# A change to a kernel

A Trainium2 kernel in raw Bass. Each change is traced through the code before it is run; then its result is given, and at the end why.

## The inputs

From the reference program:

~~~python
D_MODEL = 1024
BATCH = 1
SEQ = 256
DEPTH = 2
GRID_W = 64
CTX_LEN = 256
MIX_WIDTH = D_MODEL
A_WIDTH = MIX_WIDTH // 2
B_WIDTH = MIX_WIDTH - A_WIDTH
SHORT_CONV_W = 3
CONFORMER_CONV_W = 31
AB_IN = 3 * A_WIDTH + 2 * B_WIDTH
C_HEAD_DIM = 64
C_V_DIM = 2 * C_HEAD_DIM
C_HEADS = (MIX_WIDTH // 2) // C_V_DIM
C_QK = C_HEADS * 2 * C_HEAD_DIM
C_V = C_HEADS * C_V_DIM
HY_WIDTH = MIX_WIDTH - C_V
CD_IN = 2 * C_QK + C_V + 3 * HY_WIDTH
Q_BLOCK = 128
ROPE_THETA = 10000.0
HY_BANDS = 16
HY_EMB = 2 * HY_BANDS + 1
HY_ORDER = 64
HY_MIN_DECAY = math.log(1e-2) / 1.5
HY_MAX_DECAY = math.log(1e-2) / 0.3
N_EXPERTS = 16
EXPERT_FF = 1024
EC_CAPACITY = 2
NORM_EPS = 1e-6
SUBLN_EPS = 1e-5
NA_HEADS = 8
NA_HEAD_DIM = 64
NA_WIN_ROWS = 8
NA_WIN_COLS = 16
NA_QCOL_BLOCK = NA_WIN_COLS
NA_KCOL_BLOCK = 2 * NA_WIN_COLS
SW_HEADS = 8
SW_KV_HEADS = 2
SW_HEAD_DIM = 64
SW_WINDOW = 128
SW_BLOCK = 128
REL_BUCKETS = 32
REL_MAX_DIST = 128
D_FF = 2816
N_BRANCHES = 2
EPS = 1e-6
NEG = -1e30
def setup_inputs(seed=0):
    out = dict(first_inputs(seed))
    for name, value in second_inputs(seed + 1).items():
        if name != "x":
            out[name + "_2"] = value
    return out
def setup_inputs(seed=0):
    import zlib
    import numpy as np
    out = dict(_drawn_inputs(seed))
    spreads = {}
    factors = {'conv_b_bias': 7.278,
     'ln_b_g': 2.731,
     'ln_b_b': 8.0,
     'g_q': 4.969,
     'g_k': 5.701,
     'lam_q2': 8.0,
     'lam_k2': 6.277,
     'g_subln': 3.351,
     'hf_b1': 3.569,
     'hf_freq': 4.902,
     'hf_b2': 2.731,
     'mix_norm_2': 3.719,
     'b_gate_2': 8.0,
     'na_q_norm_2': 8.0,
     'na_k_norm_2': 8.0,
     'na_rpb_2': 4.141,
     'sw_q_norm_2': 8.0,
     'sw_k_norm_2': 8.0,
     'sw_sink_2': 8.0,
     't5_rel_table_2': 8.0}
    for name, (base, spread) in spreads.items():
        noise = np.random.default_rng([zlib.crc32(name.encode()), seed]).standard_normal(out[name].shape)
        drawn = base * np.exp(spread * noise) if base else spread * noise
        out[name] = jnp.asarray(drawn.astype(out[name].dtype))
    for name, factor in factors.items():
        out[name] = (out[name] * factor).astype(out[name].dtype)
    return out
~~~

## The kernel

This version passes the check below. Parts that the changes do not touch are left out, as marked.

~~~python
import math
import numpy as np
import concourse.bass as bass
from concourse import mybir
F32 = mybir.dt.float32
ACT = mybir.ActivationFunctionType
ALU = mybir.AluOpType
AX = mybir.AxisListType
P = 128
D = 1024
KB = D // P
T = 256
NS = 2
# ... lines 14 to 17 left out
NE, CAP = 16, 32
# ... lines 19 to 22 left out
GRID = 64
# ... lines 24 to 35 left out
    at, out = 0, {}
# ... lines 37 to 47 left out
KEPT, NKEPT = columns(("ident", P), ("ones", P), ("halves", P), ("rope_swap", P), ("slot_no", CAP))
# ... lines 49 to 79 left out
def kept_constants():
    halves = np.kron(np.eye(2), np.ones((DH, DH)))
# ... lines 82 to 85 left out
    return np.concatenate([np.eye(P), np.ones((P, P)), halves, swap, slot_no], axis=1).astype(np.float32)
# ... lines 87 to 98 left out
def middle_constants():
# ... lines 100 to 102 left out
    row, col = (tok // GRID).astype(f32), (tok % GRID).astype(f32)
    f = np.arange(P) % DH
    ang = np.where((f < 32)[:, None], row[None], col[None]).astype(f32) * inv[f % 16][:, None]
# ... lines 106 to 121 left out
class Signal:
    def __init__(self, nc, name, known, unit=1):
        self.name, self.unit, self.n = name, unit, 0
        self.sem = nc.alloc_semaphore(name)
        self.known, self.table = known.get(name), {}
    def up(self, key=None, steps=1):
        self.n += steps * self.unit
        if key is not None:
            assert key not in self.table, key
            self.table[key] = self.n
        return self.sem, steps * self.unit
    def at(self, key):
        return self.sem, 1 if self.known is None else self.known[key]
    def now(self):
        return self.sem, self.n
class Engine:
    def __init__(self, eng):
        self.eng, self.seen = eng, {}
    def wait_ge(self, sem, value):
        if value > self.seen.get(sem.name, 0):
            self.seen[sem.name] = value
            self.eng.wait_ge(sem, value)
class Box:
    pass
def chunk_plan(a):
    plan = []
    def add(name, src):
        plan.append((name, src, src.shape[0] // P))
# ... lines 150 to 158 stand in the diff
                for q in range(KB // 2):
                    rows = w[l, e, :, 2 * P * q:2 * P * (q + 1)] if (e, which) == (NE - 1, 2) else w[l, e, 2 * P * q:2 * P * (q + 1), :]
                    add(("expert", l, e, which, q), rows)
    column = lambda g, j: a["w_in_ab"][0][:, AW * AB_COLUMN[g] + P * j:AW * AB_COLUMN[g] + P * j + P]
    step = lambda kind, j: add(("in_ab", kind, j), np.concatenate([column(g, j) for g in AB_GROUPS[kind]], axis=1))
    for c in range(KB // 2):
        for h in range(2):
            add(("ada_columns", h, c), a["w_ada"][0, :, D * h + 256 * c:D * h + 256 * c + 256])
        if c < FIRST_STEPS:
            step(*AB_STEPS[c])
    for n, (kind, j) in enumerate(AB_STEPS):
        if n >= FIRST_STEPS:
            step(kind, j)
        for l, pair, q in AB_QUARTERS[n] if n >= FIRST_STEPS else []:
            ada_quarter(l, pair, q)
        if n == FIRST_STEPS - 1:
            for l, pair, q in sum(AB_QUARTERS[:FIRST_STEPS], []):
                ada_quarter(l, pair, q)
    for jp in dict.fromkeys(j // 2 for j in AB_OUT_ORDER):
# ... lines 178 to 194 stand in the diff
        for c in range(FB // 2):
            add(("gate", l, n, c), gate[:, 256 * c:256 * c + 256])
            add(("up", l, n, c), up[:, 256 * c:256 * c + 256])
        for c in range(FB // 2):
            add(("down", l, n, c), down[256 * c:256 * c + 256, :])
    for l in range(LAYERS):
        ffn(l, 1)
        for c in (0, 1, 2, 3, 6, 7, 8, 4, 5, *range(9, 17)):
            add(("in_2", l, c), a["w_in_2"][l][:, 256 * c:256 * c + 256])
        for n, w in (("na", a["w_branch_na_2"]), ("sw", a["w_branch_sw_2"])):
            for c in range(2):
                add(("branch", l, n, c), w[l][:, 512 * c:512 * c + 512])
        for c in range(KB // 2):
# ... lines 208 to 213 stand in the diff
_QUARTERS = [(l, pair, q) for l, pair in ((0, 1), (0, 2), (1, 0)) for q in range(KB // 2)]
AB_QUARTERS = [_QUARTERS[n:n + 1] for n in range(4)] + [_QUARTERS[n:n + 2] for n in range(4, 12, 2)]
CONVS = ((0, 0), (0, 1), (1, 0), (1, 1), (0, 2), (1, 2))
def conv_chunk(c, n):
    return 1536 + (512, 1024, 0)[n] + 256 * c
WEIGHT_SUMS = (4, 5)
PRODUCTS = ((0, 1, 2), (3, 4, 5))
FIRST_BANK, TURN_BANK = 6, 7
# ... lines 222 to 245 left out
def pack_stream(plan):
    out = np.empty((len(plan), P * SLOT), np.float32)
    for i, n in transfers(plan):
        to = out[i:i + n].reshape(P, n, SLOT)
        for c, (_, src, k) in enumerate(plan[i:i + n]):
            to[:, c] = src.reshape(k, P, -1).transpose(1, 0, 2).reshape(P, SLOT)
    return out.reshape(-1)
def memory(nc):
    M = Box()
# ... lines 255 to 265 left out
        at = top[0]
# ... lines 267 to 276 left out
    M.ring = [hold(f"ring{s}", 2 * SLOT) for s in range(SLOTS // 2)]
    M.H, M.U = hold("hidden", NS, KB, T), hold("normed", NS, KB, T)
    M.vec, M.kept = hold("vectors", NVEC), hold("kept", NKEPT)
    M.lvec = hold("layer_vectors", LAYERS, NLVEC)
    M.sinks = hold("sinks", LAYERS, SW_H)
    modulation = top[0]
    M.MOD = hold("modulation", 2, 6, KB, NS)
    M.FOLD = hold("folded_gains", 2, 2, KB, NS)
    M.small = hold("small", 256)
    M.cond = M.small.rearrange("p (k m) -> p k m", k=KB)
    M.eps = hold("epsilons", 2)
    arena = top[0]
    assert arena + 4 * ARENA <= nc.sbuf_usable_end
    M.banks = [nc.alloc_psum_tensor(f"bank{b}", [P, 512], F32) for b in range(8)]
    end1 = ARENA - NMIDDLE - 2048 - TT * 2 * T
    far = Carve(end1, ARENA)
    M.dft, M.HF = far("dft", TT, 2 * T), far("filter_freq", 4, AW)
    M.COS, M.SIN = far("cos", T), far("sin", T)
    at = far.at
    M.idft, M.htok = far("idft", 4, T), Carve(at, ARENA)("hf_taps", TT, AW)
    ab = M.ab = Box()
    c = Carve(0, end1)
    M.ada_row, M.ada_turned = c("ada_row", 512), c("ada_turned", 2, 32)
# ... lines 300 to 312 left out
    ab.ones = ab.mean[:, 0:P]
    ab.decay = ab.Y[:, JB:JB + TT, :]
    M.moe = []
    for l in range(2):
        m = Box()
        S = NS - l
        m.streams = tuple(range(S))
        n = 2 * S * KB * NE + 2 * S * NE + 16
        c = Carve(end1 - n, end1)
        m.WR, m.shift, m.groups = c(f"moe{l}_router", S, KB, 2, NE), c(f"moe{l}_shift", S * NE), c(f"moe{l}_groups", S * NE)
        m.root, m.rinv = c(f"moe{l}_root", 8), c(f"moe{l}_rinv", 8)
        m.U2T = (M.U if S == NS else M.U[:, 0:1]).rearrange("p s k t -> p (s k t)").rearrange("p (b d) -> p b d", d=D)
# ... lines 325 to 331 left out
        at = -(-third.at // 8) * 8
# ... lines 333 to 336 left out
        m.YG = (last if l else third)(f"moe{l}_results", S, D)
# ... lines 338 to 340 left out
        if l:
            m.ada_row, m.ada_turned = last("ada_late_row", 2 * P), last("ada_late_turned", 2 * 4 * NS)
        c = Carve(at, at + 2048)
        m.W0, m.W1, m.mask, m.cum, m.ones_row = (c(f"moe{l}_{n}", T) for n in ("top0", "top1", "mask", "cum", "ones"))
# ... lines 345 to 347 left out
    M.more_ring = {0: [[chunk("ring_filter_freq", end1 + TT * 2 * T), chunk("ring_pads", -(-low // 8) * 8)],
                       [chunk("ring_z", -(-low // 8) * 8 + SLOT), chunk("ring_filter", -(-high // 8) * 8)]],
                   1: [[put("ring_low", arena + 4 * n, 2 * SLOT)], [put("ring_high", arena + 4 * (n + 2 * SLOT), 2 * SLOT)],
                       [put("ring_far", arena + 4 * end1, 2 * SLOT)],
                       [M.H[:, 1].rearrange("p k t -> p (k t)"), M.U[:, 1].rearrange("p k t -> p (k t)")]]}
# ... lines 353 to 357 left out
    cd.Q, cd.K, cd.V = c("cd_q", HEADS, T), c("cd_k", HEADS, NS * T), c("cd_v", NS * TT, HEADS * P)
# ... lines 359 to 368 left out
    M.squares = {"moe0": ab.sq, "moe1": m.SG.rearrange("p (n t) -> p n t", n=2), "cd": cd.sq}
    cd.last_sq = [M.moe[0].SG, cd.sq[:, 1], cd.sq[:, 0]]
    M.squares_sum = {"moe0": ab.SG, "moe1": m.HT.rearrange("p a b -> p (a b)")[:, 0:T], "cd": cd.rinv}
# ... lines 372 to 399 left out
    y.sq = spare[:, 0:1024].rearrange("p (n t) -> p n t", n=2)
    y.sq8, y.sq8_heads = M.H[:, 1], heads[:, 0:KB * T].rearrange("p (n t) -> p n t", t=T)
    y.hid = spare[:, 0:512].rearrange("p (t n) -> p t n", t=TT)
    y.SC = [spare[:, 512 * n:512 * n + 512].rearrange("p (t k) -> p t k", t=TT) for n in range(2)]
    y.PT = [spare[:, 1024 + 512 * n:1536 + 512 * n].rearrange("p (k q) -> p k q", k=TT) for n in range(2)]
    y.t1 = [y.KA[:, 2 * n:2 * n + 2, :] for n in range(2)]
    y.g8, y.stats = [M.small[:, 2 * l:2 * l + 2] for l in range(LAYERS)], M.small[:, 16:16 + 16 * 8]
    y.rinv_t = M.small[:, 144:144 + TT]
# ... lines 408 to 420 stand in the diff
SWAP_BANK = {"k": (6, 7, 6, 7), "q": (6, 7, 4, 5)}
def vec_of(M):
    def vec(name, i=0, n=1):
        at = VEC[name][0] + i
        return M.vec[:, at:at + n]
    return vec
def kept_of(M, name):
    at, n = KEPT[name]
# ... lines 429 to 431 left out
        at = LVEC[name][0] + i
# ... lines 433 to 446 left out
    S = Box()
    S.tensor = Signal(nc, "tensor_done", known)
    S.scalar = Signal(nc, "scalar_done", known)
    S.vector = Signal(nc, "vector_done", known)
    S.pool = Signal(nc, "pool_done", known)
    S.chunk = Signal(nc, "chunk_free", known)
    S.landed = [Signal(nc, f"landed{s}", known, 16) for s in range(SLOTS + 12)]
    S.into = {n: Signal(nc, f"in_{n}", known, 16) for n in
              ("vectors", "kept", "x", "ctx", "filter", "decay", "dft", "middle", "idft", "layers", "late", "sw_bias", "na_bias")}
    S.distance = Signal(nc, "out_distance", known, 16)
    S.sent = Signal(nc, "out_sent", known, 16)
    return S
class Ring:
    def __init__(self, plan, M, S):
        self.plan, self.S = plan, S
        self.index = {name: i for i, (name, _, _) in enumerate(plan)}
# ... lines 463 to 466 left out
        at = lambda *name: self.index[name] // 2
        come = self.come = [at("expert", 0, 0, 0, 0), at("expert", 1, 0, 0, 0) + 2]
        go = [at("expert", 0, NE // 2, 0, 0), at("gate", 0, 1, 0)]
        waiting, self.place, self.before = list(range(own)), {}, {}
        last = {}
        for p in range(-(-len(plan) // 2)):
# ... lines 473 to 479 left out
            self.place[p], self.before[p] = x, last.get(x)
# ... lines 481 to 483 left out
        at = i % 2
# ... lines 485 to 488 left out
        before = self.before[i // 2]
# ... lines 490 to 493 left out
    def tile(self, name):
        i = self.index[name]
        return self.slots(i, 1)[0][0].rearrange("p (k n) -> p k n", k=self.plan[i][2])
# ... lines 497 to 545 left out
def tensor_program(nc, M, S, ring):
    pe = Engine(nc.tensor)
    done, V, A, I = S.tensor, S.vector, S.scalar, S.into
    vec, bank = vec_of(M), M.banks
    ident, ones, halves, swap = (kept_of(M, n) for n in ("ident", "ones", "halves", "rope_swap"))
    U = M.U
    def mm(o, lhsT, rhs, start, stop):
        return nc.tensor.matmul(o, lhsT, rhs, start=start, stop=stop, skip_group_check=True)
    def turn(o, x):
        return nc.tensor.transpose(o, x, ident[0:x.shape[0], 0:x.shape[0]])
    def sum_of_squares(name, l, b, squares):
        pe.wait_ge(*V.at((name, l, "squares")))
        mm(bank[b][:, 0:T], ones, squares[:, 0, :], True, True).then_inc(*done.up((name, l, "sum")))
    def ada_columns(c):
        pe.wait_ge(*A.at("cond"))
# ... lines 561 to 565 left out
        for k in range(KB):
            for j in range(4):
                ins = mm(bank[6][32 * j:32 * j + 32, P * c:P * c + P], M.cond[:, k, :], tiles[j // 2][:, k, P * (j % 2):P * (j % 2) + P],
                         k == 0, k == KB - 1)
        ins.then_inc(*(done.up(("ada_column", c)) if c else ring.free(("ada_columns", 1, 0), 2)))
    def ada_columns_turn(c):
# ... lines 572 to 574 left out
        turn(bank[7][:, P * c:P * c + P], M.ada_row[:, P * c:P * c + P]).then_inc(*done.up(("ada_column_turned", c)))
    def ada_part(l, pair, q, used=None):
        if q == 0:
            pe.wait_ge(*A.at(("ada_row",) + ((l, pair - 1) if pair else (l - 1, 2)) if (l, pair) != (0, 1) else ("ada_column", KB // 2 - 1)))
        tiles = [ring.tile(("ada", l, pair, h, q)) for h in range(2)]
        for h in range(2):
            pe.wait_ge(*ring.landed(("ada", l, pair, h, q)))
        for kk in range(2):
            k = 2 * q + kk
            for j in range(4):
                ins = mm(bank[ADA_BANKS[l, pair][0]][32 * j:32 * j + 32, :], M.cond[:, k, :], tiles[j // 2][:, kk, 512 * (j % 2):512 * (j % 2) + 512],
                         k == 0, k == KB - 1)
                if used and (kk, j) == (0, 0):
                    ins.then_inc(*ring.free(*used))
        ins.then_inc(*ring.free(("ada", l, pair, 1, q), 2))
    def ada_turn(l, pair):
        pe.wait_ge(*A.at(("ada_row", l, pair)))
        for c in range(4):
            ins = turn(bank[ADA_BANKS[l, pair][1]][:, P * c:P * c + P], M.ada_row[:, P * c:P * c + P])
# ... lines 594 to 605 stand in the diff
        pe.wait_ge(*A.at(("section_row", sec)))
        for c in range(2):
            ins = turn(bank[b][:, at + P * c:at + P * c + P], row[:, P * c:P * c + P])
        ins.then_inc(*done.up(("section_turn", sec)))
    def filter_step(n):
        ab = M.ab
        if n < 2:
            w, x, rows = ((ab.fw1, ab.z, 33), (ab.fw2, ab.hid, 64))[n]
            if n == 0:
# ... lines 615 to 636 left out
    def square_sums_of(squares, S_, b, last):
        for t in range(TT):
            for i in range(S_):
                c = t * S_ + i
                ins = mm(bank[b][:, c:c + 1], squares[:, T * i + P * t:T * i + P * t + P], ones[:, 0:1], (c, last) == (0, False), last)
        return ins
    def square_sums(tag, S_, b):
        pe.wait_ge(*S.pool.at((tag, "squares", KB - 2)))
        square_sums_of(M.squares_sum[tag], S_, b, False)
        pe.wait_ge(*A.at((tag, "square", KB - 1)))
        square_sums_of(M.squares[tag][:, (KB - 1) % 2], S_, b, True).then_inc(*done.up((tag, "sum")))
    def route(l, tag, k):
# ... lines 649 to 656 stand in the diff
        if k % together == together - 1:
            for n in range(4):
                kk, i = k - k % together + n // S_, n % S_
                ins = mm(bank[0][32 * n:32 * n + 32, 0:T], m.WR[:, i, kk].rearrange("p w e -> p (w e)"), M.H[:, i, kk, :], kk < together, k == KB - 1)
            ins.then_inc(*done.up((f"moe{l}", "routed", k)))
        if k == KB - 1:
            square_sums(f"moe{l}", NS - l, 2)
            pe.wait_ge(*A.at((f"moe{l}", "logits")))
# ... lines 665 to 669 left out
        elif l == 0:
            pe.wait_ge(*A.at(("ada_turned", 1, 0)))
# ... lines 672 to 675 left out
    def project_back(l, tag, kind, rhs, w, order):
        for c in range(KB // 2):
# ... lines 678 to 680 left out
            for half in range(2):
                n = 2 * c + half
                b = BACK_BANKS[tag][n % 4]
                if n >= 4:
                    pe.wait_ge(*V.at((tag, "back", n - 4)))
                for i, k in enumerate(order):
                    if tag == "ab" and n == 0:
                        pe.wait_ge(*(A.at(("y_b", k - JB)) if k >= JB else V.at(("y_a", k))))
                    if tag == "cd" and n == 0:
                        pe.wait_ge(*V.at(("hyena_gated", k - HEADS) if k >= HEADS else ("attended", k)))
                    ins = mm(bank[b][:, 0:w], tile[:, k, P * half:P * half + P], rhs[:, k, :], i == 0, i == KB - 1)
# ... lines 692 to 697 stand in the diff
        pe.wait_ge(*V.at("pads_zero"))
        for n in range(6):
            ins = mm(bank[4][:, 0:T], ab.PB[:, 0, 0:P], ab.PA[:, 0, 0:T], n == 0, n == 5)
        ins.then_inc(*done.up("zeros"))
        pe.wait_ge(*V.at("ones"))
        for s in range(NS):
            for i in range(JB):
                pe.wait_ge(*(V if s else A).at(("ab", "square", s, i)))
                for half in range(2):
                    ins = mm(bank[5 - s][:, 0:T], ab.ones, ab.first_sq[:, s, i, T * half:T * half + T], (i, half) == (0, 0), (i, half) == (JB - 1, 1))
# ... lines 708 to 745 left out
        for n, (kind, j) in enumerate(AB_STEPS):
# ... lines 747 to 759 left out
            if n >= FIRST_STEPS - 1:
                for i, quarter in enumerate(AB_QUARTERS[n] if n >= FIRST_STEPS else sum(AB_QUARTERS[:FIRST_STEPS], [])):
                    ada_part(*quarter, (("ada_columns", 1, KB // 2 - 1), 4) if (n, i) == (FIRST_STEPS - 1, 0) else None)
        for n, j in enumerate(AB_OUT_ORDER):
# ... lines 764 to 767 left out
            if n == 0:
                ada_turn(*AB_PAIRS[len(AB_STEPS) - 1])
                pe.wait_ge(*S.pool.at(("ln_total", JB - 1)))
                mm(bank[4][:, :], ones, ab.sum, True, True).then_inc(*done.up("ln_mean"))
            if n == 1:
                pe.wait_ge(*V.at(("filter_taps", TT - 1)))
                pe.wait_ge(*S.pool.at(("ln_squares", JB - 1)))
                mm(bank[5][:, :], ones, ab.sum, True, True).then_inc(*done.up("ln_sum"))
        pe.wait_ge(*A.at("ln_root"))
        pe.wait_ge(*V.at(("centred", 0)))
        project_back(0, "ab", "out_ab", ab.Y, 512, (*range(JB, KB), *range(JB)))
    def moe(l):
# ... lines 780 to 805 stand in the diff
            pe.wait_ge(*V.at((tag, "hot_w", g)))
            for i in range(S_):
                for t in range(TT):
                    ins = turn(bank[GATHER[0]][:, (2 * i + t) * P:(2 * i + t + 1) * P], m.OH[:, 2 * i + t, :])
            ins.then_inc(*done.up((tag, "scatter", g)))
        XE = m.XE
        GATE, UP, TURN, DOWN, OUT = 0, 1, 3, 4, 5
        GATHER = (2, 5, 6, 7)
        def gather(g, q):
# ... lines 815 to 827 left out
        def into(g, e, which, q):
# ... lines 829 to 833 left out
            for kk in range(2):
                k = 2 * q + kk
                pe.wait_ge(*(V if q % 2 else A).at((tag, "gathered", g, k)))
                for half in range(2):
                    ins = mm(bank[(GATE, UP)[which]][64 * half:64 * half + 64, :], XE[:, k, e, :], w[:, kk, 512 * half:512 * half + 512],
                             k == 0, k == KB - 1)
            ins.then_inc(*ring.free(name))
        def down(g, e, q):
# ... lines 842 to 844 left out
            for kk in range(2):
                k = 2 * q + kk
                half, c = divmod(k, 4)
                for oh in range(2):
                    ins = mm(bank[DOWN][64 * oh:64 * oh + 64, :], m.HT[:, c, 64 * half:64 * half + 64],
                             w[:, kk, 512 * oh:512 * oh + 512], k == 0, k == KB - 1)
# ... lines 851 to 871 left out
        for g in range(NE // EG):
            for e in range(EG):
# ... lines 874 to 892 left out
                if (l, g, e) == (0, 0, 0):
                    pe.wait_ge(*A.at(("ada_turned", 1, 1)))
# ... lines 895 to 920 left out
    def mixer_cd():
        cd = M.cd
        section_part(4, 0)
        pe.wait_ge(*S.pool.at(("cd", "squares", CD_FIRST - 1)))
        square_sums_of(M.squares_sum["cd"], NS, 0, False)
        section_part(4, 1)
        pe.wait_ge(*V.at(("cd", "squares")))
        square_sums_of(cd.last_sq[2], NS, 0, True).then_inc(*done.up(("cd", "sum")))
        section_part(4, 2)
        section_part(4, 3)
        pe.wait_ge(*V.at(("cd", "diagonal")))
        mm(bank[5][:, :], ones, flat(cd.diag), True, True).then_inc(*done.up(("cd", "rinv")))
# ... lines 933 to 955 left out
        for h in range(HEADS):
# ... lines 957 to 959 left out
            if h == 0:
                section_turn(4)
                pe.wait_ge(*V.at("lambda_products"))
                mm(bank[7][:, 0:2], ones, cd.lam[:, 0:2], True, True).then_inc(*done.up("lambda_sums"))
# ... lines 964 to 1022 left out
        def sub_sum(h):
            pe.wait_ge(*A.at(("sub_square", h)))
            mm(bank[5][:, T:2 * T], ones, cd.Y[:, h, :], True, True).then_inc(*done.up(("sub_sum", h)))
# ... lines 1026 to 1091 left out
    def layer(l, rest):
# ... lines 1093 to 1109 left out
        def ffn(n, squares, between=None):
# ... lines 1111 to 1158 left out
            def first_group(gate, up, first, x, z, w, s, t):
# ... lines 1160 to 1189 left out
                for tt in range(TT):
                    ins = mm(bank[TURN_BANK][:, tt:tt + 1], squares[:, 0, P * tt:P * tt + P], ones[:, 0:1], True, True)
# ... lines 1192 to 1223 left out
            for c in range(last):
# ... lines 1225 to 1228 left out
                for what, b in DOWN.items():
                    if c == 0:
                        key = {0: ("x", groups - 1), 1: ("z", groups - 1), 2: ("w", groups - 1)}.get(b, ("w", groups - 2))
# ... lines 1232 to 1262 left out
        before = None
# ... lines 1264 to 1402 left out
def scalar_program(nc, a, M, S, ring):
    act = Engine(nc.scalar)
    done, V, TE, I = S.scalar, S.vector, S.tensor, S.into
    vec, bank = vec_of(M), M.banks
# ... lines 1407 to 1412 left out
    def shifted(tag, l, n, streams):
        for k in range(KB):
            for s in streams:
                act.wait_ge(*V.at((tag, "scaled", k, s)))
                nc.scalar.activation(U[:, s, k, :], U[:, s, k, :], ACT.Identity,
                                     bias=M.MOD[:, l, 3 * n, k, s:s + 1]).then_inc(*done.up((tag, "normed", k, s)))
    def ada_row(l, pair):
        act.wait_ge(*S.chunk.at(("ada", l, pair, 1, KB // 2 - 1)))
        nc.scalar.copy(M.ada_row, bank[ADA_BANKS[l, pair][0]][:, :]).then_inc(*done.up(("ada_row", l, pair)))
    def ada_turned(l, pair):
        act.wait_ge(*TE.at(("ada_turn", l, pair)))
        if 3 * l + pair >= 2:
            act.wait_ge(*V.at(("ada",) + divmod(3 * l + pair - 2, 3)))
# ... lines 1426 to 1433 stand in the diff
        nc.scalar.copy(turned.rearrange("p (c j s) -> p c j s", c=2, j=4),
                       bank[b][:, at:at + 2 * P].rearrange("p (c j m) -> p c j m", c=2, j=4)[:, :, :, 0:NS]).then_inc(*done.up(("section_turned", sec)))
    def sine(n):
        ab = M.ab
        act.wait_ge(*V.at(("sine", n)))
        if n:
            act.wait_ge(*TE.at(("filter", 1)))
        nc.scalar.activation(ab.hid[0:64, :], ab.arg[0:64, :], ACT.Sin).then_inc(*done.up(("sine", n)))
    def filter_freq(f):
        act.wait_ge(*TE.at(("filter", 3, f)))
        nc.scalar.copy(M.HF[:, f, :], bank[5 + f % 2][:, :]).then_inc(*done.up(("filter_freq", f)))
    def mixer_ab():
# ... lines 1446 to 1453 left out
        nc.scalar.activation(M.cond[:, :, 0], vec("c", 0, KB), ACT.Silu).then_inc(*done.up())
        nc.scalar.activation(M.cond[:, :, 1], vec("c_ctx", 0, KB), ACT.Silu).then_inc(*done.up("cond"))
# ... lines 1456 to 1459 left out
        for s in range(NS):
            act.wait_ge(*TE.at(("ab", "sum", s)))
            root(("ab", "root", s), ab.rinv[:, s * T:s * T + T], bank[5 - s][:, 0:T], 1.0 / D, MAIN)
        turned = M.ada_turned[:, 0, :].rearrange("p (c j s) -> p c j s", c=KB // 2, j=4)
        for c in range(KB // 2):
            act.wait_ge(*(TE.at(("ada_column", c)) if c else S.chunk.at(("ada_columns", 1, 0))))
            nc.scalar.copy(M.ada_row[:, P * c:P * c + P], bank[6][:, P * c:P * c + P]).then_inc(*done.up(("ada_column", c)))
            act.wait_ge(*TE.at(("ada_column_turned", c)))
            nc.scalar.copy(turned[:, c], bank[7][:, P * c:P * c + P].rearrange("p (j m) -> p j m", j=4)[:, :, 0:NS]).then_inc(*done.up(("ada_column_turned", c)))
# ... lines 1469 to 1485 left out
        for n, (kind, j) in enumerate(AB_STEPS):
# ... lines 1487 to 1491 left out
            else:
                if j:
                    act.wait_ge(*V.at(("pad_a", j - 1)))
                nc.scalar.copy(ab.GI, bank[step_banks("conv", j)[0]][:, :]).then_inc(*done.up(("gate_in", j)))
            if FILTER_AFTER.get(n - 1, 2) < 2:
                sine(FILTER_AFTER[n - 1])
            if n - 1 in AB_PAIRS:
                ada_turned(*AB_PAIRS[n - 1])
            if n in AB_PAIRS:
                ada_row(*AB_PAIRS[n])
# ... lines 1502 to 1508 left out
        ada_turned(*AB_PAIRS[len(AB_STEPS) - 1])
# ... lines 1510 to 1513 left out
    def square(tag, k, streams):
        n = len(streams)
# ... lines 1516 to 1519 left out
        before = k - 3 if own else k - 2
# ... lines 1521 to 1523 left out
    def moe(l, before):
        m, S_ = M.moe[l], NS - l
        tag = f"moe{l}"
        def tokens(k):
            act.wait_ge(*TE.at((tag, "tokens", k)))
            nc.scalar.copy(m.U2T[:, :, P * k:P * k + P], bank[6 + k % 2][:, 0:2 * S_ * P].rearrange("p (b d) -> p b d", d=P)).then_inc(*done.up((tag, "tokens", k)))
        for k in range(KB):
            act.wait_ge(*V.at((before, "back", k)))
            square(tag, k, m.streams)
            if k == KB - 1:
                act.wait_ge(*TE.at((tag, "routed", k)))
                nc.scalar.copy(m.logits, bank[0][:, 0:T]).then_inc(*done.up((tag, "logits")))
# ... lines 1536 to 1538 left out
        root((tag, "root"), m.root[:, 0:TT * S_], bank[2][:, 0:TT * S_], 1.0 / D, MAIN)
# ... lines 1540 to 1542 left out
        if l == 0:
            ada_row(1, 1)
        else:
            section_row(5)
            section_turned(5)
        def scatter(g):
            act.wait_ge(*TE.at((tag, "scatter", g)))
            nc.scalar.copy(m.SW, bank[2][:, 0:S_ * T]).then_inc(*done.up((tag, "scatter", g)))
        def last_down():
# ... lines 1552 to 1554 left out
            for q in range(KB // 2):
                act.wait_ge(*S.chunk.at(("expert", l, NE - 1, 2, q)))
                for i in range(S_):
                    ins = nc.scalar.copy(m.YG[CAP * e:CAP * e + CAP, i, 2 * P * q:2 * P * q + P], bank[4 - q % 2][CAP * i:CAP * i + CAP, 0:P])
# ... lines 1559 to 1563 left out
        for g in range(NE // EG):
# ... lines 1565 to 1572 left out
            for e in range(EG):
# ... lines 1574 to 1577 left out
                if (l, g, e) == (0, 0, 0):
                    ada_turned(1, 1)
# ... lines 1580 to 1585 left out
                for i in range(S_):
                    ins = nc.scalar.copy(m.YG[CAP * e:CAP * e + CAP, i, 0:512], bank[4][CAP * i:CAP * i + CAP, :])
# ... lines 1588 to 1594 left out
    def mixer_cd():
# ... lines 1596 to 1600 left out
        root(("cd", "root"), cd.root, bank[0][:, 0:NS * TT], 1.0 / D, MAIN)
        shifted("cd", 1, 0, (0, 1))
        section_row(4)
        def copy_head(what, h, dst, n):
            act.wait_ge(*(S.chunk.at(("in_cd", (512 if what == "k" else 0) + 256 * (h // 2))) if h % 2 else TE.at((what, "product", h))))
            nc.scalar.copy(dst[:, h, :], bank[h][:, 0:n]).then_inc(*done.up((what, "copied", h)))
# ... lines 1607 to 1619 left out
        act.wait_ge(*V.at(("ada", 1, 2)))
# ... lines 1621 to 1627 left out
        def short_conv(c, n):
# ... lines 1629 to 1631 left out
            nc.scalar.copy(cd.pad[:, :, 1:T + 1], bank[6 + i % 2][:, :].rearrange("p (c t) -> p c t", c=2)).then_inc(*done.up(("conv", c, n)))
# ... lines 1633 to 1637 left out
        def turned(h, qt):
# ... lines 1639 to 1641 left out
            nc.scalar.copy(cd.PT[:, :, P * qt:P * qt + P], bank[4][:, :].rearrange("p (k q) -> p k q", k=4)).then_inc(*done.up(("turned", h, qt)))
# ... lines 1643 to 1648 left out
        def product_turned():
            for t in range(TT):
                act.wait_ge(*TE.at(("product_t", t)))
                nc.scalar.copy(cd.UT[:, t, :], bank[t][:, :]).then_inc(*done.up(("product_t", t)))
# ... lines 1653 to 1679 left out
    def layer(l):
# ... lines 1681 to 1690 left out
        def ffn(n):
            tag = f"ffn{n}"
            groups = FB // 2
            def turned(c):
                act.wait_ge(*TE.at((tag, l, "turned", c)))
                nc.scalar.copy(flat(y.HID[:, 2 * c:2 * c + 2, :]), bank[TURN_BANK][:, :]).then_inc(*done.up((tag, l, "hidden", c)))
            for c in range(groups):
# ... lines 1698 to 1700 left out
                nc.scalar.copy(y.first, bank[first_bank(c)][:, 0:T]).then_inc(*done.up((tag, l, "first", c)))
                if c == 0:
                    act.wait_ge(*TE.at((tag, l, "sum")))
                    root((tag, l, "root"), y.rinv_t, bank[TURN_BANK][:, 0:TT], 1.0 / D, MAIN)
                if (l, n, c) == (0, 1, 3):
                    act.wait_ge(*TE.at("distance"))
                    nc.scalar.copy(y.dist[0:SW_H, :], bank[TURN_BANK][0:SW_H, :]).then_inc(*done.up("distance"))
# ... lines 1708 to 1718 left out
            nc.scalar.copy(y.back[0], bank[DOWN["A11 B11"]][:, :]).then_inc(*done.up((tag, l, "back")))
# ... lines 1720 to 1723 left out
        root(("mix", l, "root"), y.rinv, bank[7][:, 0:T], 1.0 / D, MAIN)
# ... lines 1725 to 1753 left out
        def turned(m):
            for i in range(2):
# ... lines 1756 to 1758 left out
                nc.scalar.copy(reversed_queries(flat(y.PT[i])), bank[2 + i][:, :].rearrange("p (n q) -> p n q", q=P)).then_inc(*done.up(("turned_2", l, m, i)))
        def values(m):
            act.wait_ge(*TE.at(("values_2", l, m)))
            nc.scalar.copy(y.OUT2[:, m, :], bank[6][:, 0:T]).then_inc(*done.up(("out_2", l, m)))
# ... lines 1763 to 1780 left out
def vector_program(nc, M, S, ring):
    dve = Engine(nc.vector)
    done, A, TE, I = S.vector, S.scalar, S.tensor, S.into
    v = nc.vector
    vec, bank = vec_of(M), M.banks
    H, U = M.H, M.U
    def scaled(tag, l, n, streams, rinv):
        for k in range(KB):
            for i, s in enumerate(streams):
# ... lines 1790 to 1795 left out
    def ada(l, pair):
        turned = turned_of(M, l, pair)
        dve.wait_ge(*A.at(("ada_turned", l, pair)))
        for j in range(4):
            sec, k = 2 * pair + j // 2, 4 * (j % 2)
            bias = vec("b_ada", (l * 6 + sec) * KB + k, 4).rearrange("p (k o) -> p k o", o=1).broadcast_to([P, 4, NS])
            ins = v.tensor_tensor(M.MOD[:, l, sec, k:k + 4, :], turned[:, :, j, :], bias, ALU.add)
            ins.then_inc(*done.up(("ada", l, pair) if j == 3 else None))
    def section(sec):
        turned = section_of(M, sec)[3].rearrange("p (c j s) -> p j c s", c=2, j=4)
        dve.wait_ge(*A.at(("section_turned", sec)))
        bias = vec("b_ada", (6 + sec) * KB, KB).rearrange("p (j c o) -> p j c o", c=2, o=1).broadcast_to([P, 4, 2, NS])
        to = M.MOD[:, 1, sec].rearrange("p (j c) s -> p j c s", c=2)
        v.tensor_tensor(to, turned, bias, ALU.add).then_inc(*done.up(("ada", 1, 2) if sec == 4 else ("ada_late",)))
    def fold(l, n):
        g = vec("g_ffn" if n else "g_mix", l * KB, KB)
        dve.wait_ge(*done.at(("ada", l, 2 if n else 0)))
# ... lines 1813 to 1837 left out
            t = n - 2
            dve.wait_ge(*I["decay"].at("all"))
            dve.wait_ge(*TE.at(("filter", 2, t)))
            v.tensor_tensor(M.htok[:, t, :], bank[5][:, :], ab.decay[:, t, :], ALU.mult).then_inc(*done.up(("filter_taps", t)))
    def back(tag, kind, l, streams):
        for n in range(KB):
            c, half = divmod(n, 2)
            dve.wait_ge(*(S.chunk.at((kind, c)) if half else TE.at((tag, "back", n))))
            for i, s in enumerate(streams):
                ins = v.scalar_tensor_tensor(out=H[:, s, n, :], in0=bank[BACK_BANKS[tag][n % 4]][:, i * T:i * T + T], scalar=M.MOD[:, l, 2, n, s:s + 1],
                                             in1=H[:, s, n, :], op0=ALU.mult, op1=ALU.add)
                ins.then_inc(*done.up((tag, "back", n) if s == streams[-1] else None))
    def mixer_ab():
        ab = M.ab
        v.memset(M.eps[:, 0:1], EPS).then_inc(*done.up())
        v.memset(M.eps[:, 1:2], SUB_EPS).then_inc(*done.up("eps"))
        v.memset(M.cond, 0.0).then_inc(*done.up("cond_zero"))
        v.memset(ab.PA, 0.0).then_inc(*done.up())
        v.memset(ab.PB, 0.0).then_inc(*done.up("pads_zero"))
        v.memset(ab.ones, 1.0).then_inc(*done.up("ones"))
        dve.wait_ge(*I["ctx"].at("all"))
        for i in range(JB):
            x = flat(H[:, 1, 2 * i:2 * i + 2, :])
            v.tensor_tensor(ab.first_sq[:, 1, i, :], x, x, ALU.mult).then_inc(*done.up(("ab", "square", 1, i)))
# ... lines 1862 to 1867 left out
        turned = M.ada_turned[:, 0, :].rearrange("p (c h k s) -> p c h k s", c=KB // 2, h=2, k=2)
        bias = vec("b_ada", 0, 2 * KB).rearrange("p (h k o) -> p h k o", h=2, o=1)
        for c in range(KB // 2):
# ... lines 1871 to 1875 left out
            v.tensor_tensor(M.MOD[:, 0, 0:2, ks, :], turned[:, c], bias[:, :, ks, :].broadcast_to([P, 2, 2, NS]),
                            ALU.add).then_inc(*done.up(("ada", 0, 0) if c == KB // 2 - 1 else None))
# ... lines 1878 to 1913 left out
        for n, (kind, j) in enumerate(AB_STEPS):
# ... lines 1915 to 1923 left out
            if n - 1 in AB_PAIRS:
                ada(*AB_PAIRS[n - 1])
# ... lines 1926 to 1939 left out
        ada(*AB_PAIRS[len(AB_STEPS) - 1])
# ... lines 1941 to 1945 left out
    def router_weights(l):
# ... lines 1947 to 1949 left out
        one = m.groups.rearrange("p (s e) -> p s e", s=len(m.streams))
# ... lines 1951 to 1954 left out
                v.tensor_tensor(one, one if g > 1 else rows[:, 0:1], rows[:, g:g + 1], ALU.add).then_inc(*done.up((f"moe{l}", "groups") if g == 3 else None))
                dve.wait_ge(*done.now())
        for s in m.streams:
            for n, x in enumerate((M.FOLD[:, l, 1, :, s], M.MOD[:, l, 3, :, s])):
                x = x.rearrange("p (k o) -> p k o", o=1).broadcast_to([P, KB, NE])
                last = (s, n) == (m.streams[-1], 1)
                v.tensor_tensor(m.WR[:, s, :, n, :], w, x, ALU.mult).then_inc(*done.up((f"moe{l}", "weights") if last else None))
    def moe(l):
        m, S_ = M.moe[l], NS - l
# ... lines 1964 to 1970 stand in the diff
        spread = lambda x: x.rearrange("p (a o) -> p a o", o=1).broadcast_to([P, TT * S_, NE])
        rinv = m.rinv[:, 0:TT * S_]
        dve.wait_ge(*A.at((tag, "root")))
        v.reciprocal(rinv, m.root[:, 0:TT * S_]).then_inc(*done.up())
        dve.wait_ge(*done.now())
        dve.wait_ge(*TE.at((tag, "logits")))
        v.tensor_tensor(m.tmp, logits, spread(rinv), ALU.mult).then_inc(*done.up())
        dve.wait_ge(*done.now())
        by_token = m.tmp.rearrange("p (t s) e -> p t (s e)", t=TT)
        v.tensor_tensor(by_token, by_token, wide(m.shift, TT), ALU.add).then_inc(*done.up())
# ... lines 1981 to 1992 left out
        for _ in range(CAP // 8):
            dve.wait_ge(*done.now())
            v.max(m.m8[0:R, :], src[0:R, :]).then_inc(*done.up())
            dve.wait_ge(*done.now())
            v.match_replace(dst[0:R, :], m.m8[0:R, :], src[0:R, :], -1.0).then_inc(*done.up())
            src, dst, spare = dst, spare, dst
        dve.wait_ge(*done.now())
        v.tensor_scalar(m.mask[0:R, :], src[0:R, :], 0.0, None, ALU.is_lt).then_inc(*done.up())
        dve.wait_ge(*done.now())
        v.tensor_tensor_scan(m.cum[0:R, :], m.ones_row[0:R, :], m.mask[0:R, :], 0.0, ALU.mult, ALU.add).then_inc(*done.up())
        dve.wait_ge(*done.now())
        v.tensor_tensor(m.cum[0:R, :], m.cum[0:R, :], m.mask[0:R, :], ALU.mult).then_inc(*done.up((tag, "slots")))
        dve.wait_ge(*TE.at((tag, "slots")))
        v.tensor_copy(m.POS.rearrange("p t r -> p (t r)"), bank[4][:, 0:TT * R]).then_inc(*done.up((tag, "places")))
# ... lines 2007 to 2047 left out
        def out(g, n):
# ... lines 2049 to 2051 left out
            for i, s in enumerate(m.streams):
# ... lines 2053 to 2057 left out
        for g in range(NE // EG):
            gathered(g)
            hot_weighted(g)
            if g == 0:
                section(5) if l else ada(1, 1)
# ... lines 2063 to 2230 left out
        at = LVEC[name + "_norm"][0]
# ... lines 2232 to 2234 left out
        at = LVEC[name + "_norm"][0] + 4 * half
# ... lines 2236 to 2246 left out
    def layer(l):
# ... lines 2248 to 2265 left out
        def ffn(n):
# ... lines 2267 to 2280 left out
            def pair(b):
                return bank[b][:, :].rearrange("p (n t) -> p n t", n=2)
            def first_sums(c):
# ... lines 2284 to 2287 left out
                v.tensor_tensor(y.C1, pair(PRODUCTS[c % 2][0]), wide(y.first, 2), ALU.add).then_inc(*done.up((tag, l, "x", c)))
            def more_sums(c):
# ... lines 2290 to 2294 left out
                v.tensor_tensor(y.C2, pair(b), wide(y.C1[:, 1, :], 2), ALU.add).then_inc(*done.up())
                dve.wait_ge(*done.now())
                v.tensor_tensor(y.C22, y.C2[:, 0, :], bank[b][:, T:2 * T], ALU.add).then_inc(*done.up((tag, l, "z", c)))
            def last_sums(c):
                dve.wait_ge(*S.chunk.at(("up", l, n, c)))
                dve.wait_ge(*done.now())
                v.tensor_tensor(y.C2, y.C2, pair(PRODUCTS[c % 2][2]), ALU.add).then_inc(*done.up((tag, l, "w", c)))
# ... lines 2302 to 2375 left out
            def add(to, x, what, key=None):
                w = product_of(what)
                dve.wait_ge(*done.now())
                v.tensor_tensor(to, x, w, ALU.add).then_inc(*done.up(key))
# ... lines 2380 to 2517 left out
    done, V, A, TE, I = S.pool, S.vector, S.scalar, S.tensor, S.into
# ... lines 2519 to 2529 left out
        gate, up, tw = ring.tile(("gate", l, n, 0)), ring.tile(("up", l, n, 0)), y.TW[0]
# ... lines 2531 to 2582 left out
    M, S = memory(nc), signals(nc, known)
    ring = Ring(plan, M, S)
# ... lines 2585 to 2604 left out
def kernel(**inputs):
# ... lines 2606 to 2608 left out
    def build(known):
# ... lines 2610 to 2612 left out
        out = nc.dram_tensor("out", (D, T), F32, kind="ExternalOutput").ap()
        return nc, program(nc, args, out, plan, known)
    _, known = build({})
    nc, _ = build(known)
    r = run_bass_kernel_spmd(nc, [{f"in_{n}": v for n, v in arrays.items()}], core_ids=[0])
    return np.ascontiguousarray(r.results[0]["out"].T)[None]
~~~

## The check

Each version is built for the chip and then run in the instruction-level simulator with its race detector on. The run must end, and the outputs must be finite and agree with the reference within bounds. A version can fail by a data race, a semaphore race, a deadlock, NaN or inf, wrong values, a read of memory that it has not written, or a refusal by the build. The simulator fills memory that was never written with NaN and refuses most reads of bytes that still belong to an earlier tile. The race detector takes semaphore waits and drains, with what follows from them, as order. Queue order serves between TensorE's matmuls and transposes, except in the row-tile case below; on another engine it does not order a compute instruction's write after an earlier compute instruction's read, whatever the distance. It also counts as data races, when nothing orders them, two engines on one PSUM bank and 32-partition quadrant, reads included; two matmuls from different row tiles of one tiling mode into one bank and quadrant; and two Pool instructions in which different Q7 cores both read or both write the same 16 partitions, the cores being counted from each operand's start partition. A wait on an engine's compute instruction covers its earlier compute instructions. Most reads of SBUF or PSUM bytes last written under another tensor's name are refused, padding included.

## Change 1, to the kernel above

~~~diff
--- before.py
+++ after.py
@@ -150,9 +150,6 @@
     def ada_quarter(l, pair, q):
         for h in range(2):
             add(("ada", l, pair, h, q), a["w_ada"][l, 2 * P * q:2 * P * (q + 1), D * (2 * pair + h):D * (2 * pair + h + 1)])
-    def ada(l, pair):
-        for q in range(KB // 2):
-            ada_quarter(l, pair, q)
     def experts(l):
         for e in range(NE):
             for which, w in enumerate((a["w_gate"], a["w_up"], a["w_down"])):
@@ -178,17 +175,23 @@
         add(("in_ab", "out", jp), np.concatenate([column("gate_out", 2 * jp + jj) for jj in range(2)], axis=1))
     for c in range(KB // 2):
         add(("out_ab", c), a["w_out_ab"][0][:, 256 * c:256 * c + 256])
-    ada(1, 1)
-    def ada_section(l, sec):
-        for q in range(KB // 2):
-            add(("ada_section", l, sec, q), a["w_ada"][l, 2 * P * q:2 * P * (q + 1), D * sec:D * sec + D])
+        for q in LATE_QUARTERS.get(c, ()):
+            ada_quarter(1, 1, q)
+    def ada_section_quarter(l, sec, q):
+        add(("ada_section", l, sec, q), a["w_ada"][l, 2 * P * q:2 * P * (q + 1), D * sec:D * sec + D])
+    for q in WINDOW_QUARTERS:
+        ada_quarter(1, 1, q)
     experts(0)
-    ada_section(1, 4)
+    for q in range(KB // 2):
+        ada_section_quarter(1, 4, q)
     for c0 in (512, 768, 0, 256, 1024, 1280, *(conv_chunk(*x) for x in CONVS)):
         add(("in_cd", c0), a["w_in_cd"][0][:, c0:c0 + 256])
     for c in range(KB // 2):
         add(("out_cd", c), a["w_out_cd"][0][:, 256 * c:256 * c + 256])
-    ada_section(1, 5)
+        for q in LATE_QUARTERS.get(c, ()):
+            ada_section_quarter(1, 5, q)
+    for q in WINDOW_QUARTERS:
+        ada_section_quarter(1, 5, q)
     experts(1)
     def ffn(l, n):
         gate, up, down = (a[f"ffn{n}_w_{x}_2"][l] for x in ("gate", "up", "down"))
@@ -208,6 +211,7 @@
             add(("out_2", l, c), a["w_out_2"][l][:, 256 * c:256 * c + 256])
         ffn(l, 2)
     return plan
+LATE_QUARTERS, WINDOW_QUARTERS = {1: (0, 1, 2, 3)}, ()
 AB_GROUPS = {"glu": ("glu_g", "glu_a"), "conv": ("gate_in", "val")}
 AB_STEPS = (("glu", 0), ("conv", 0), ("glu", 1), ("glu", 2), ("conv", 1), ("glu", 3), ("conv", 2), ("conv", 3))
 FIRST_STEPS = 2
@@ -408,13 +412,13 @@
     return M
 def section_of(M, sec):
     if sec == 4:
-        return 2, (3, 0), M.ada_row[:, 0:2 * P], M.ada_turned[:, 1, 0:8 * NS]
-    return 3, (3, 2 * P), M.moe[1].ada_row, M.moe[1].ada_turned
+        return (2, 0), (3, 0), M.ada_row[:, 0:2 * P], M.ada_turned[:, 1, 0:8 * NS]
+    return (1, T), (3, 2 * P), M.moe[1].ada_row, M.moe[1].ada_turned
 def turned_of(M, l, pair):
     return M.ada_turned[:, (3 * l + pair) % 2, :].rearrange("p (c j s) -> p c j s", c=4, j=4)
 BACK_BANKS = {"ab": (4, 5, 1, 2), "cd": (2, 3, 4, 5)}
 CD_FIRST = KB - 3
-SHIFT_BANK = (3, 1)
+SHIFT_AT = ((0, T), (1, 0))
 ADA_BANKS = {(l, pair): (6, 7) for l, pair in ((0, 1), (0, 2), (1, 0))} | {(1, 1): (3, 4)}
 SPECTRUM_BANK = {0: 2, 2: 3, 1: 0, 3: 1}
 TIME_BANK = (6, 0, 1, 7)
@@ -594,12 +598,12 @@
         ins.then_inc(*done.up(("ada_turn", l, pair)))
     def section_part(sec, q):
         name = ("ada_section", 1, sec, q)
-        tile, b = ring.tile(name), section_of(M, sec)[0]
+        tile, (b, at) = ring.tile(name), section_of(M, sec)[0]
         pe.wait_ge(*ring.landed(name))
         for kk in range(2):
             k = 2 * q + kk
             for j in range(4):
-                ins = mm(bank[b][32 * j:32 * j + 32, 0:2 * P], M.cond[:, k, :], tile[:, kk, 2 * P * j:2 * P * j + 2 * P], k == 0, k == KB - 1)
+                ins = mm(bank[b][32 * j:32 * j + 32, at:at + 2 * P], M.cond[:, k, :], tile[:, kk, 2 * P * j:2 * P * j + 2 * P], k == 0, k == KB - 1)
         ins.then_inc(*ring.free(name))
     def section_turn(sec):
         _, (b, at), row, _ = section_of(M, sec)
@@ -649,8 +653,9 @@
         m, S_ = M.moe[l], NS - l
         if k == 0:
             pe.wait_ge(*V.at((f"moe{l}", "weights")))
+            b, at = SHIFT_AT[l]
             for kk in range(KB):
-                ins = mm(bank[SHIFT_BANK[l]][:, 0:S_ * NE], ones, m.WR[:, :, kk, 1, :], kk == 0, kk == KB - 1)
+                ins = mm(bank[b][:, at:at + S_ * NE], ones, m.WR[:, :, kk, 1, :], kk == 0, kk == KB - 1)
             ins.then_inc(*done.up((f"moe{l}", "shift")))
         pe.wait_ge(*V.at((tag, "back", k)))
         together = 4 // S_
@@ -692,6 +697,8 @@
                     if n and i == KB // 2:
                         route(l, tag, n - 1)
                 ins.then_inc(*(ring.free(name) if half else done.up((tag, "back", n))))
+            for q in LATE_QUARTERS.get(c, ()):
+                section_part(5, q) if l else ada_part(1, 1, q)
         route(l, tag, KB - 1)
     def mixer_ab():
         ab = M.ab
@@ -780,26 +787,15 @@
         m, S_ = M.moe[l], NS - l
         R = S_ * NE
         tag = f"moe{l}"
-        if l == 0:
-            pe.wait_ge(*V.at((tag, "shift")))
-            ada_part(1, 1, 0)
         pe.wait_ge(*V.at((tag, "affinity")))
         for t in range(TT):
             ins = turn(bank[5][0:R, P * t:P * t + P], m.AF[:, t, :])
         ins.then_inc(*done.up((tag, "affinity")))
-        if l == 0:
-            ada_part(1, 1, 1)
-            ada_part(1, 1, 2)
-        else:
-            for q in range(KB // 2):
-                section_part(5, q)
         pe.wait_ge(*V.at((tag, "slots")))
         for t in range(TT):
             ins = turn(bank[4][:, R * t:R * t + R], m.cum[0:R, P * t:P * t + P])
         ins.then_inc(*done.up((tag, "slots")))
-        if l == 0:
-            ada_part(1, 1, 3)
-        else:
+        if l:
             section_turn(5)
         pe.wait_ge(*A.at((tag, "tokens", KB - 1)))
         def scatter(g):
@@ -1426,8 +1422,8 @@
         nc.scalar.copy(turned_of(M, l, pair), bank[ADA_BANKS[l, pair][1]][:, :].rearrange("p (c j m) -> p c j m", c=4, j=4)[:, :, :, 0:NS]).then_inc(*done.up(("ada_turned", l, pair)))
     def section_row(sec):
         act.wait_ge(*S.chunk.at(("ada_section", 1, sec, KB // 2 - 1)))
-        b, _, row, _ = section_of(M, sec)
-        nc.scalar.copy(row, bank[b][:, 0:2 * P]).then_inc(*done.up(("section_row", sec)))
+        (b, at), _, row, _ = section_of(M, sec)
+        nc.scalar.copy(row, bank[b][:, at:at + 2 * P]).then_inc(*done.up(("section_row", sec)))
     def section_turned(sec):
         act.wait_ge(*TE.at(("section_turn", sec)))
         _, (b, at), _, turned = section_of(M, sec)
@@ -1964,7 +1960,8 @@
         R = S_ * NE
         tag = f"moe{l}"
         dve.wait_ge(*TE.at((tag, "shift")))
-        v.tensor_copy(m.shift, bank[SHIFT_BANK[l]][:, 0:R]).then_inc(*done.up((tag, "shift")))
+        b, at = SHIFT_AT[l]
+        v.tensor_copy(m.shift, bank[b][:, at:at + R]).then_inc(*done.up((tag, "shift")))
         v.memset(m.ones_row, 1.0).then_inc(*done.up())
         logits = bank[4][:, 0:TT * S_ * NE].rearrange("p (a e) -> p a e", e=NE)
         af = m.AF.rearrange("p t (s e) -> p (t s) e", e=NE)
~~~

### Trace

1. The diff, hunk by hunk.
- Plan: the `ada` helper goes. The four `("ada",1,1,h,q)` quarters now follow `("out_ab",1)`. The four `("ada_section",1,5,q)` chunks follow `("out_cd",1)`. Section 4 keeps its place.
- `LATE_QUARTERS = {1: (0,1,2,3)}`; `WINDOW_QUARTERS` is empty.
- `section_of`: section 4 stays at bank 2, column 0. Section 5 moves from bank 3, columns 0:256, to bank 1, columns 256:512.
- `SHIFT_AT`: the layer 0 shift moves from bank 3 to bank 0, columns 256:288. Layer 1 stays at bank 1, columns 0:16.
- `section_part`, `section_row`, `route` and the vector `moe` copy take the new offsets.
- `project_back` issues four `ada_part(1,1,q)` (l=0) or four `section_part(5,q)` (l=1) after c=1.
- Tensor `moe` loses those calls and, for l=0, `pe.wait_ge(*V.at((tag, "shift")))`.

2. Plan order. TensorE consumes out chunk 0, out chunk 1, the late quarters, then out chunks 2 and 3, which matches the new plan. The ring moves chunks in pairs, and the insertions are 8 chunks (layer 0) and 4 chunks (layer 1), so the parity of every later index is unchanged. `at("expert",0,0,0,0)` and `at("expert",1,0,0,0)` keep their values, since chunks only moved within the span before them. The ring internals are left out.

3. Schedule of `project_back`. `route(l, tag, n - 1)` runs at i=4 of step n. So route(0) is inside n=1 (c=0), route(1) inside n=2, route(2) inside n=3, then the late quarters, and route(3) inside n=4. When the late quarters are issued, TensorE has waited on `V.at((tag,"back",2))` and nothing later.

4. Layer 0 shift in bank 0. The shift group writes columns 256:288 on all 128 partitions, with `start` at kk=0, and ends at k=0. Router matmuls write `bank[0][32n:32n+32, 0:T]` with `together = 4 // 2 = 2`, so at k=1, 3, 5, 7, with `start = kk < 2`. The Trainium skill, "PSUM — Partial Sum Buffer", states that a first matmul clears bits over the bank and quadrant but leaves the data. The shift group is complete by then, so its values survive.

5. Is the VectorE read of bank 0 ordered against those router writes? The same page counts two engines on one bank and quadrant as a collision even on disjoint columns, so the position of `v.tensor_copy(m.shift, bank[0][:, 256:288])` matters. It opens the vector `moe(l)`, behind `back(...)` on the same queue as far as the function layout shows; the calling lines are left out. Its only printed wait is `TE.at((tag,"shift"))`.

6. Running that order. Route(5) is issued inside n=6, before the increment that back(6) waits for, so the copy follows it through the TensorE count. Route(7) is the final `route(l, tag, KB - 1)`. It waits `V.at((tag,"back",7))`, then issues four matmuls into all four quadrants of bank 0. VectorE finishes back(7) and goes on to the shift copy, whose wait was met at k=0. TensorE does not wait on `V (moe0,"shift")` before route(7), and VectorE does not wait on `("routed",7)` before the copy. The only TensorE wait on that key in the old code was removed and stood later in any case. Both accesses are released by back(7) and neither orders the other: a TensorE write and a VectorE read on bank 0, all quadrants.

7. ScalarE also reads bank 0: `nc.scalar.copy(m.logits, bank[0][:, 0:T])` after `TE.at((tag,"routed",7))` and `V back 7`. No printed wait ties it to the VectorE shift copy, and reads from two engines on one bank and quadrant count as a race. Lines inside `square` are partly left out.

8. Does the placement in step 5 matter? If the copy ran earlier, between two `back` steps, TensorE's wait on the next `back` key would cover it against later routes. The diff shows it directly under `tag = f"moe{l}"` in `moe`, while `back` is a closed loop over n=0..7 containing no such call. The vector `moe` later waits on `A (tag,"root")`, which depends on back(7) through the squares, so `moe` cannot precede `back` without a hang. The copy therefore follows back(7), and step 6 stands.

9. `ada_part(1,1,q)` moved earlier, into bank 3 (`ADA_BANKS[1,1] = (3,4)`). `BACK_BANKS["ab"] = (4,5,1,2)` excludes bank 3, and the shift has left it, which explains dropping the shift wait. q=0 waits on `A ("ada_row",1,0)`, which ScalarE raises in the AB step loop, before `project_back`; no cycle arises. Earlier bank 3 readers include those of the step banks of the AB steps, whose assignment is left out. The group opens at k=0 and closes at k=7 with no other matmul between. `ada_row(1,1)` still waits on chunk `("ada",1,1,1,3)`, now met sooner, and it overwrites `M.ada_row` at the same place in ScalarE's program.

10. `section_part(5,q)` into bank 1, columns 256:512, 256 floats wide, ending at the bank edge. `BACK_BANKS["cd"] = (2,3,4,5)` avoids bank 1. The layer 1 shift group finished at route(0), so its data at 0:16 survives the section's `start`. The VectorE copy of bank 1 follows back(7), whose wait on chunk `("out_cd",3)` is raised by a matmul later than the section matmuls, so write precedes read. ScalarE's `section_row(5)` reads bank 1 after `root`. The printed ScalarE waits before it are `V back 7`, TensorE keys and a chunk key; none covers the VectorE shift copy of bank 1. Lines 1540 to 1542 are left out and could hold a later VectorE wait, so this second pair stays open.

11. `section_turn(5)` still writes bank 3, columns 256:512, after `A ("section_row",5)`. It now follows `V (tag,"slots")`, which covers back(5), the last reader of bank 3 under "cd". Up matmuls on bank 1 come after the `gathered` waits, which follow the shift copy on VectorE.

12. Keys: the `V (tag,"shift")` increment remains and no new key is waited on. All new operands are PSUM slices inside one bank, written by TensorE and read by VectorE or ScalarE, and SBUF use is unchanged.

13. Weighing. Plan order, accumulation bits and bounds hold, and no deadlock appears. The first fault is step 6: in layer 0 the VectorE shift copy out of bank 0 and the route(7) matmuls into bank 0 have no order on any schedule, since both hang on back(7) alone. The ScalarE logits copy of step 7 and the bank 1 pair of step 10 come behind it. The forecast is a PSUM bank data race.

Verdict before the run: it fails with a data race (chance of passing: 7 in 100).

### Result

The version failed with a data race.

~~~text
PsumBankConflict: PSUM bank conflict (core 0): PE WRITE(bank0) and the earlier DVE READ(bank0) both use PSUM bank 0, partitions 0-31, and nothing orders them: the earlier instruction is DVE instruction #254 and engine PE is only synchronized with DVE instructions through #253.
Prior Instruction I-10510 : DVE TensorCopy out=[dt.float32@moe0_shift_91_set:[[32, 128], [1, 32]]] in=[dt.float32@bank0_set+256:[[512, 128], [1, 32]]]  update:S[vector_done]++1
Current Instruction I-1828 :  PE Matmult wait:S[vector_done]>=253 out=[dt.float32@bank0_set:[[512, 32], [1, 256]]] in=[dt.float32@hidden_55_set+1536:[[4096, 128], [1, 256]], dt.float32@moe0_router_90_set+192:[[512, 128], [1, 32]]] start_tensor_calc=False stop_tensor_calc=True tile_size=(128, 32) tile_position=(0, 0) 
~~~

## Trying a fix

Step 6 found it: DVE instruction #254, reading `bank0_set+256`, is the layer 0 shift copy. The PE matmul waits only for 253, the count of back(7). Route(7) must wait for the copy; through `("routed",7)` that wait also orders the ScalarE reads of steps 7 and 10.

~~~diff
--- before.py
+++ after.py
@@ -659,4 +659,6 @@
             ins.then_inc(*done.up((f"moe{l}", "shift")))
         pe.wait_ge(*V.at((tag, "back", k)))
+        if k == KB - 1:
+            pe.wait_ge(*V.at((f"moe{l}", "shift")))
         together = 4 // S_
         if k % together == together - 1:
~~~

The last router matmuls now wait for count 254 in layer 0. The shift copy needs only back(7) and the k=0 shift group, both issued earlier, so no cycle appears. ScalarE reads the logits and section row 5 after `("routed",7)`, hence after the copies. The risk left is in unprinted ring waits or layer 1 code, where the moved section loads have not yet been exercised; the printed orders support a pass. Chance of passing: 86 in 100.

The patched version passed the check.

The pass confirms that waiting for the shift copy before route(7) closes the bank 0 conflict and builds without deadlock; it was not run on a chip. The patch cures the fault and keeps the change. The layer 1 effect was not tested alone. In layer 0 the copy could instead stand between two `back` steps, directly after back(n) with n even: the next router matmuls into bank 0 wait for back(n + 1), which covers it. Directly after back(1), back(3) or back(5) it would race with route(n), which waits only for back(n). This was not run.

## Why change 1 failed

The rule is in the message and in the Trainium skill, "PSUM — Partial Sum Buffer": two engines on one bank and quadrant collide even on disjoint columns. On a chip an overlap raises `PSUM_COLLISION` and the read can return wrong values (not run).

The original kernel was safe: the layer 0 shift lay in bank 3, and `pe.wait_ge(*V.at((tag, "shift")))` preceded `ada_part(1, 1, 0)`.

The trace in hindsight. Step 6 decided it, and the message bears it out. Steps 5 and 8 inferred the copy's place after `back` without the calling lines; the message settles that for layer 0. Steps 2, 7, 9 and 10 rested partly on left-out lines. The failing run stopped before the pairs of steps 7 and 10 could show, so neither was seen as a fault. The patched version orders both: TensorE waits for the shift copy before the last router matmuls, and ScalarE waits for those before its logits copy and so before `section_row(5)`.

To carry over. When a PSUM result moves into spare columns of a bank that other matmuls write, find where its reader stands in that engine's program and check that every access by another engine to that bank and quadrant, read or write, is ordered before or after the reader.
